# A change to a kernel

A Trainium2 kernel in raw Bass. Each change is traced through the code before it is run; then its result is given, and at the end why.

## The inputs

From the reference program:

~~~python
D_MODEL = 1024
BATCH = 1
SEQ = 512
DEPTH = 1
GRID_W = 64
POOL_WINDOWS = (2, 4, 8, 16)
POOL_WIDTH = D_MODEL // 2
POOL_GROUP = POOL_WIDTH // len(POOL_WINDOWS)
ATTN_HEADS = 8
HEAD_DIM = (D_MODEL // 2) // ATTN_HEADS
ATTN_WIDTH = ATTN_HEADS * HEAD_DIM
MIX_WIDTH = POOL_WIDTH + ATTN_WIDTH
WIN_ROWS_MAX = 8
WIN_COLS = 16
N_EXPERTS = 16
EC_CAPACITY = 2
D_EXPERT = 2 * D_MODEL
PLE_DIM = 256
RMS_EPS = 1e-6
DEPTH_2 = 2
N_A_LAYERS = DEPTH_2 // 2
N_B_LAYERS = DEPTH_2 - N_A_LAYERS
EPS = 1e-6
CHUNK = 128
A_WIDTH = 2 * D_MODEL
A_GROUP_WIDTH = 256
A_GROUPS = A_WIDTH // A_GROUP_WIDTH
HEAD_DIM_2 = 128
DILATED_GROUPS = ((128, 1), (512, 4), (2048, 16))
N_GROUPS = len(DILATED_GROUPS)
Q_HEADS_PER_GROUP = D_MODEL // HEAD_DIM_2
KV_HEADS_PER_GROUP = 2
Q_PER_KV = Q_HEADS_PER_GROUP // KV_HEADS_PER_GROUP
N_Q_HEADS = N_GROUPS * Q_HEADS_PER_GROUP
N_KV_HEADS = N_GROUPS * KV_HEADS_PER_GROUP
B_WIDTH = Q_HEADS_PER_GROUP * HEAD_DIM_2
BAND = 128
def setup_inputs(seed=0):
    out = dict(first_inputs(seed))
    for name, value in second_inputs(seed + 1).items():
        if name != "x":
            out[name + "_2"] = value
    return out
def setup_inputs(seed=0):
    import zlib
    import numpy as np
    out = dict(_drawn_inputs(seed))
    spreads = {}
    factors = {'norm_mix': 4.053,
     'pool_scale': 4.054,
     'q_norm': 8.0,
     'k_norm': 8.0,
     'rpb': 5.334,
     'norm_ffn': 4.328,
     'norm_ple': 8.0,
     'norm_ple_post': 6.953,
     'a_ada_b_2': 8.0,
     'a_norm_g_2': 6.822,
     'a_sgu_g_2': 8.0,
     'a_b_spatial_2': 8.0,
     'kv_ada_b_2': 8.0,
     'kv_norm_g_2': 8.0,
     'k_norm_g_2': 8.0,
     'b_ada_b_2': 8.0,
     'b_norm_g_2': 8.0,
     'b_q_norm_g_2': 8.0}
    for name, (base, spread) in spreads.items():
        noise = np.random.default_rng([zlib.crc32(name.encode()), seed]).standard_normal(out[name].shape)
        drawn = base * np.exp(spread * noise) if base else spread * noise
        out[name] = __import__('jax').numpy.asarray(drawn.astype(out[name].dtype))
    for name, factor in factors.items():
        out[name] = (out[name] * factor).astype(out[name].dtype)
    return out
~~~

## The kernel

This version passes the check below. Parts that the changes do not touch are left out, as marked.

~~~python
from contextlib import ExitStack
import numpy as np
import concourse.bass as bass
from concourse import mybir
P = 128
D = 1024
KD = D // P
S = 512
NT = S // P
HD1, H1 = 64, 8
ROWS, COLS = 8, 64
WIN = 16
NE, CAP, F = 16, 64, 2048
# ... lines 14 to 20 left out
ADDS = 8 * (NE + 1)
# ... lines 22 to 24 left out
AX = mybir.AxisListType
# ... lines 26 to 35 left out
def grid_constants():
    i = np.arange(P)
    ident = np.eye(P, dtype=np.float32)
# ... lines 39 to 54 left out
        kc = (np.concatenate([16 * k + np.arange(16) for k in kts]))
# ... lines 56 to 67 left out
def bass_kernel(nc, a, out):
# ... lines 69 to 75 left out
    with ExitStack() as ctx:
        base = (nc.sbuf_base + 31) // 32 * 32
        def at(name, kb, shape, dt=F32):
            return nc.alloc_sbuf_tensor_at(name, shape, dt, offset=base + int(kb * 1024))
        X = at("x_res", 0, [P, NT, D])
# ... lines 81 to 90 left out
        XNORM = (_bh, _ah, _bh, _bh, _q2, _q2)
        FULL = [at(f"full{i}", 144 + 2 * i, [P, S]) for i in range(2)]
        SQ = [at(f"square{i}", 148 + 2 * i, [P, S]) for i in range(2)]
# ... lines 94 to 116 left out
        GROW = at("gain_row", 152, [P, D])
# ... lines 118 to 124 left out
        WR = at("w_router_sb", 194.5, [P, KD, P // 4])
# ... lines 126 to 128 left out
        VV = at("v_rows", 152, [P, NT, 2 * D])
# ... lines 130 to 151 left out
        CE = at("const_early", 201, [P, 3 * P + CAP])
# ... lines 153 to 157 left out
        ident, blocks64, jmod = CE[:, 0:P], CE[:, P:2 * P], CE[:, 2 * P:3 * P]
# ... lines 159 to 162 left out
        SS, MS, STD, RSTD = st(0, 4), st(4, 4), st(8, 4), st(12, 4)
# ... lines 164 to 183 left out
        def spread(ap, n):
            return bass.AP(ap.tensor, ap.offset, [list(ap.ap[0]), list(ap.ap[1]), [0, n]])
# ... lines 186 to 189 left out
        stream, n_of, before = [], {"W": [], "A": []}, {}
# ... lines 191 to 226 left out
        W_AV = []
# ... lines 228 to 247 left out
        order, fills, count = [], {}, {"act": 0, "dve": 0, "lo": 0, "head": 0, "o": 0}
        ring, holder = [0], {}
        def note(key, eng, at_bank=None):
            count[eng] += 1
            if at_bank is None:
                at_bank = ring[0]
                ring[0] = (at_bank + 1) % 8
            fills[key] = (len(order), eng, count[eng], at_bank, holder.get(at_bank))
            holder[at_bank] = key
            order.append(key)
        def note_norm(k):
            if k == 5:
                count["lo"] += KD
                return
            for kc in range(KD):
                if k == 0 and kc == 6:
# ... lines 264 to 272 stand in the diff
        ITEMS1 = [(c, t) for c in range(H1 // 2) for t in range(NT)]
        N1 = len(ITEMS1)
        def ended_in(i):
# ... lines 276 to 283 left out
        for i in range(N1 + 1):
# ... lines 285 to 296 left out
            if j is not None:
# ... lines 298 to 300 left out
        ring[0] = 0
        for g in range(4):
            note(("pool", g), "lo")
# ... lines 304 to 313 stand in the diff
                note(("proj", h, t), "act")
        note(("pos_t",), "dve")
        COUNT_BEFORE_E = dict(count)
        ring[0] = 0
        holder.clear()
        note_norm(2)
# ... lines 320 to 328 stand in the diff
            if h == 1:
                note(("ada", 2, 0), "dve")
                note(("ada", 2, 1), "dve")
# ... lines 332 to 419 left out
        def bank(key):
            return PS[fills[key][3]]
        def fill_no(key):
            return fills[key][0] + 1
        PS = [ctx.enter_context(nc.psum_tensor(f"bank{i}", [P, 512], F32)) for i in range(8)]
        def sem(name):
            return ctx.enter_context(nc.semaphore(name))
        loaded = [sem(f"slab_loaded{i}") for i in range(RING)]
        hi_ready, lo_ready = sem("w_hi_ready"), sem("w_lo_ready")
        half_used, e_used = sem("first_slab_used"), sem("expert_slab_used")
        e_loaded = [sem(f"expert_loaded{i}") for i in range(RING_E)]
        place_free = sem("expert_place_free")
        filled = sem("bank_filled")
        f_hi, f_lo = sem("split_hi"), sem("split_lo")
        freed = {"act": sem("bank_read_by_act"), "dve": sem("bank_read_by_dve"), "lo": f_lo,
                 "head": sem("head_scaled"), "o": sem("outputs_copied")}
        ada_fold = sem("ada_folded")
        s_const, s_rows, s_x = sem("consts_loaded"), sem("rows_loaded"), [sem(f"x_loaded{t}") for t in range(NT)]
        s_wins, s_ga, s_wp, s_cnt = sem("windows_loaded"), sem("gate_a_bias"), sem("w_pool_loaded"), sem("counts_loaded")
        s_rpb, s_pad, s_bias = sem("rpb_loaded"), sem("rpb_zeroed"), sem("bias_loaded")
        s_init, s_cols, s_csil, s_cexp = sem("dve_init"), sem("cols_ready"), sem("c_silu"), sem("c_exp")
        n_sq, n_ms, n_sqrt, n_rstd, n_xn, n_xa = (sem(x) for x in ("norm_sq", "norm_ms", "norm_sqrt", "norm_rstd", "norm_x", "norm_x_act"))
        h_sq, h_rec = sem("head_sq"), sem("head_rec")
        p_step = sem("pool_step")
# ... lines 444 to 449 stand in the diff
        v_silu, v_xg, v_xe, v_st, v_ht, v_y = (sem(x) for x in ("e_silu", "e_rows", "e_chosen", "e_sel_t", "e_hidden_t", "e_y"))
        d_selg, d_sel, d_cur, d_hid, d_add = (sem(x) for x in ("e_selg", "e_sel", "e_cur", "e_hidden", "e_added"))
        g_small, s_ws, s_bs, s_gb = sem("gmlp_step"), sem("w_spatial_loaded"), [sem("b_spatial0"), sem("b_spatial1")], sem("gate_b_bias")
        c_step, c_exp = sem("merge_step"), sem("merge_exp")
        c_mid, d_own, d_dil = sem("merge_sum"), sem("diagonals_own"), sem("diagonals_dilated")
        kv_full, b_full = sem("kv_norm_scaled"), sem("b_norm_scaled")
        used_by, halves = {}, [0]
        def tm_used(ws, key):
            halves[0] += 1
            used_by[ws[0]] = (half_used, halves[0])
# ... lines 460 to 491 left out
        def e_last(kb):
            return NE * SLABS_E - RING_E + E_PLACES.index(kb) + 1
        def raw3(n, k):
            return RAW[slot(n)][:, :].rearrange("p (k n) -> p k n", k=k)
        def tile_of(ap, g, t):
# ... lines 497 to 503 stand in the diff
            if k in BY_BOTH and t % 2:
# ... lines 505 to 511 stand in the diff
            return ap[:, ::-1].rearrange("p (c r) -> p c r", r=ROWS)
        def to_order(ap, g):
            return ap if g == 0 else ap.rearrange("p (i r) -> p r i", r=NT)
# ... lines 515 to 524 left out
        def pair2(u):
            d, t, h = PAIRS[u]
            keys = [(1, t), (2, t)] if d else [(0, t - 1), (0, t)] if t else [(0, t)]
            return d, t, h, keys, len(keys) * P
        slopes = [2.0 ** (-8.0 * (i + 1) / (NG * H2)) for i in range(NG * H2)]
        LGX = at("logits_x", 193.5, [P, NT, NE])
        FSM = at("ffn_small2", 194, [P, 64])
        RMX, RSM, RRC = FSM[:, 0:4], FSM[:, 4:8], FSM[:, 8:12]
# ... lines 533 to 536 left out
        e_sq, v_sq, g_act, x_mul, s_ada, zeroed, g_mul = sem("e_sq"), sem("v_sq"), sem("gmlp_act"), sem("x_mul"), sem("ada_scaled"), sem("zeroed"), sem("gated_values")
# ... lines 538 to 631 left out
        def _(pool):
# ... lines 633 to 649 left out
            for g in range(4):
# ... lines 651 to 674 left out
                nc.gpsimd.tensor_tensor(mean, cur[:, 8:8 + S], CNT[:, :], ALU.mult).then_inc(p_step, 1)
                n += 1
                pool.wait_ge(p_step, n)
                nc.gpsimd.tensor_tensor(UP[:, g, 8:8 + S], mean, UP[:, g, 8:8 + S],
                                        ALU.subtract).then_inc(p_step, 1)
# ... lines 680 to 682 left out
        def _(pe):
            mm = nc.tensor.matmul
            at_fill = [0]
            def begin(key, ends_next=True):
                if ends_next:
                    ends(key)
                before_ = fills[key][4]
                if before_ is not None:
                    pe.wait_ge(freed[fills[before_][1]], fills[before_][2])
                return bank(key)
            def ends(key):
                assert order[at_fill[0]] == key, (order[at_fill[0]], key)
# ... lines 695 to 710 stand in the diff
                        pe.wait_ge(s_rows, 16 * (len(COL_ROWS) + 2))
                        b = begin(("cols",))
                        nc.tensor.transpose(b[:, 0:NCOL], ROWS_IN[0:NCOL, :], ident[0:NCOL, 0:NCOL]).then_inc(filled, 1)
# ... lines 714 to 716 left out
            def fm_chunk(w, c, key, ah, al, f0=None):
                hi, lo = slab_ready(w)
                b = begin(key)
                for kc in range(KD):
                    if f0 is not None:
                        pe.wait_ge(f_lo, f0 + kc + 1)
                    cols = slice(kc * 256 + c * P, kc * 256 + (c + 1) * P)
                    mm(b[:, :], hi[:, cols], ah[:, kc, :], start=(kc == 0), stop=False)
# ... lines 725 to 737 stand in the diff
                            if f0 is not None and t == 0:
                                pe.wait_ge(f_lo, f0(kc))
                            a_hi, a_lo = ah[:, kc, t * P:(t + 1) * P], al[:, kc, t * P:(t + 1) * P]
                            r = slice(k * 512, (k + 1) * 512)
                            first, final = s == 0 and k == 0, s == 1 and k == 3
                            mm(b[:, :], a_hi, hi[:, r], start=first, stop=False)
                            mm(b[:, :], a_hi, lo[:, r], start=False, stop=False)
                            last = mm(b[:, :], a_lo, hi[:, r], start=False, stop=final)
                        if s == 1:
                            ends(keys[t])
                            last.then_inc(filled, 1)
                    if s == 0:
                        last.then_inc(half_used, 1)
                        if between is not None:
                            between()
            def from_lo(f0):
                return lambda kc: f0 + kc + 1
            def head_squares(key, j, ones_ap, sq=None):
                pe.wait_ge(h_sq, j + 1)
                b = begin(key)
                mm(b[:, :], ones_ap, SQ[j % 2 if sq is None else sq][:, :], start=True, stop=True).then_inc(filled, 1)
# ... lines 759 to 793 left out
            for i in range(N1 + 1):
# ... lines 795 to 821 left out
                if i:
                    pe.wait_ge(freed["act"], fills[("a1t", i - 1, 1)][2])
                    b = begin(("ot1", c), ends_next=False) if tr == 0 else bank(("ot1", c))
                    for k, kt in enumerate(kts):
                        for x in range(2):
                            last = mm(b[x * HD1:(x + 1) * HD1, tr * P:(tr + 1) * P],
                                      V1[:, kt, (2 * c + x) * HD1:(2 * c + x + 1) * HD1],
                                      PT1[x][:, k * P:(k + 1) * P], start=(k == 0), stop=(k == len(kts) - 1),
                                      skip_group_check=True)
                    if tr == NT - 1:
                        ends(("ot1", c))
                        last.then_inc(filled, 1)
            def pooled_products():
                pe.wait_ge(s_wp, 16)
                for g in range(4):
# ... lines 837 to 846 stand in the diff
                        b = begin(("pt", c))
                        for t in range(NT):
# ... lines 849 to 866 stand in the diff
            b = begin(("aff_t",))
            for t in range(NT):
                last = nc.tensor.transpose(b[0:NE, t * P:(t + 1) * P], AFF[:, t, 0:NE], ident)
            last.then_inc(filled, 1)
            pe.wait_ge(f_lo, 18)
            hi, lo = slab_ready(W_PROJ)
            for h in range(2):
                for t in range(NT):
                    b = begin(("proj", h, t))
# ... lines 876 to 882 left out
            pe.wait_ge(k_step, 5 + 16 + 3)
# ... lines 884 to 915 left out
            def expert_out(place, i):
                q, half = i // 2, i % 2
                for k in range(2):
                    for x in range(2):
                        r = slice(k * D + x * 512, k * D + (x + 1) * 512)
                        last = mm(PS[4][HALF[x], :], HT[:, 2 * q + k, HALF[half]], WE[place][:, r],
                                  start=(i == 0 and k == 0), stop=(i == 7 and k == 1), skip_group_check=True)
                last.then_inc(e_used, 1)
            def combine(t, base_):
                if t:
                    pe.wait_ge(d_add, base_ + 2 * t)
                for x in range(2):
                    mm(PS[6 + x][:, :], SELT[HALF[x], t * P:(t + 1) * P], Y[HALF[x], :], start=True, stop=True
                       ).then_inc(m_c, 1)
            pe.sem_inc(m_s, 1)
            pe.wait_ge(freed["act"], COUNT_BEFORE_E["act"])
# ... lines 932 to 937 stand in the diff
            with pe.Fori(0, NE) as e:
                for n in range(SLABS_E):
                    place = n % RING_E
# ... lines 941 to 954 left out
                    if n == 9:
                        pe.wait_ge(d_add, e * 8 + 8)
# ... lines 957 to 967 left out
            pe.wait_ge(v_st, NE + 1)
            pe.wait_ge(v_y, NE + 1)
            pe.wait_ge(v_xe, NE + 1)
            for t in range(NT):
                for x in range(2):
                    mm(PS[2 * t + x][:, :], SELT[HALF[x], t * P:(t + 1) * P], Y[HALF[x], :], start=True, stop=True
                       ).then_inc(m_c, 1)
# ... lines 975 to 987 stand in the diff
                    ada_rows(2, ACC2)
                if h == 3:
                    ada_cols(3, ACC2)
# ... lines 991 to 1073 left out
            for u in range(NU + 1):
                if u < NU:
                    d, t, h, keys, n = pair2(u)
# ... lines 1077 to 1096 left out
                if u:
                    d, t, h, keys, n = pair2(u - 1)
# ... lines 1099 to 1126 left out
            for h in range(H2):
                pe.wait_ge(d_own, NT * (h + 1))
                pe.wait_ge(d_dil, NT * (h + 1))
                b = begin(("comb", h))
                for d in range(2):
                    for t in range(NT):
                        last = mm(tile_of(b[:, :], d, t), O2[d][:, h, t, :], DG[h % 2][:, d * NT + t, :],
                                  start=(d == 0 and t == 0), stop=(d == 1), skip_group_check=True)
                last.then_inc(filled, 1)
                for _ in range(Z_STEPS[h]):
                    chunk_step(("z", 6 + z_step // KD), z_step % KD)
# ... lines 1138 to 1144 stand in the diff
                act.dma_start(X[:, t, :], a["x"][0, t * P:(t + 1) * P, :]).then_inc(s_x[t], 16)
            act.dma_start(raw3(0, KD), stream[0][0]).then_inc(loaded[0], 16)
            split_at, f = [0], [0]
            def split_upto(w_last):
                while split_at[0] <= w_last:
                    w = split_at[0]
                    n = n_of["W"][w]
                    act.wait_ge(loaded[slot(n)], 16 * (n // RING + 1))
                    if w >= 2:
                        act.wait_ge(*used_by[w - 2])
                    nc.scalar.copy(WHI[w % 2][:, :], RAW[slot(n)][:, :]).then_inc(hi_ready, 1)
                    split_at[0] += 1
            def take(key):
                act.wait_ge(filled, fill_no(key))
                return bank(key)
            def stats(k, x_ready):
                for t in range(NT):
                    act.wait_ge(*x_ready(t))
                    nc.scalar.activation(XNORM[k][:, t, :], X[:, t, :], ACT.Square, accum_out=SS[:, t:t + 1]
                                         ).then_inc(n_sq, 1)
                    act.wait_ge(n_ms, small_step(k, t))
                    nc.scalar.activation(STD[:, t:t + 1], MS[:, t:t + 1], ACT.Sqrt).then_inc(n_sqrt, 1)
            def square_row(k, t, junk):
                nc.scalar.activation(junk, X[:, t, :], ACT.Square, accum_out=SS[:, t:t + 1]).then_inc(n_sq, 1)
            def roots(k):
                act.wait_ge(n_ms, small_step(k, 0))
                nc.scalar.activation(STD[:, :], MS[:, :], ACT.Sqrt).then_inc(n_sqrt, 1)
# ... lines 1172 to 1196 left out
            def head_std(key, j, width, reader=None, at_full=None):
# ... lines 1198 to 1200 left out
                nc.scalar.activation(FULL[j % 2 if at_full is None else at_full][:, :], b[:, :], ACT.Sqrt, bias=EPSC,
                                     scale=1.0 / width).then_inc(freed["act"], 1)
            def ot1_hi(c):
                split_hi(("ot1", c), BH[:, 4 + c, :].rearrange("p (r c) -> p c r", r=ROWS), in_ap=from_grid)
            def attention1():
                for i in range(N1 + 1):
# ... lines 1207 to 1223 left out
                    if i < N1:
                        n = item1(i)[4]
                        for x in range(2):
# ... lines 1227 to 1229 left out
                            nc.scalar.activation(sp, sp, ACT.Exp, bias=NM[x], scale=-1.0, accum_out=RS[j % 4]).then_inc(a_exp, 1)
# ... lines 1231 to 1248 left out
            for t in range(NT):
                nc.scalar.copy(V1[:, t, :], take(("v", t))[:, :]).then_inc(freed["act"], 1)
# ... lines 1251 to 1256 left out
            for g in range(4):
                split_hi(("pool", g), BH[:, g, :], mul=pcol("pool_scale", g))
            split_upto(W_OUT[0][1] + 1)
# ... lines 1260 to 1277 stand in the diff
            for t in range(NT):
                act.wait_ge(freed["act"], fills[("proj", 1, t)][2])
                if t:
                    act.wait_ge(e_sq, t)
                nc.scalar.activation(JUNK[:, :], E_[:, t, :], ACT.Square, accum_out=ESS[:, t:t + 1]).then_inc(e_sq, 1)
# ... lines 1283 to 1286 left out
            def rows_in(n):
                act.wait_ge(m_x, n)
                nc.scalar.copy(XG[:, :], PS[5][:, :]).then_inc(v_xg, 1)
            def chosen_out(n):
                act.wait_ge(m_xt, n)
                nc.scalar.copy(XE[:, :, :], PS[6][:, :].rearrange("p (c j) -> p c j", c=KD // 2)).then_inc(v_xe, 1)
            rows_in(1)
            chosen_out(1)
            with act.Fori(0, NE) as e:
# ... lines 1296 to 1299 left out
                nc.scalar.copy(SELT[:, :], PS[7][:, :]).then_inc(v_st, 1)
                rows_in(e + 2)
                for h in range(2):
                    act.wait_ge(m_h, e * 2 + (h + 1))
                    nc.scalar.copy(HT[:, 4 * h:4 * h + 4, :], PS[h][:, :].rearrange("p (c j) -> p c j", c=4)
                                   ).then_inc(v_ht, 1)
                chosen_out(e + 2)
                act.wait_ge(e_used, e * SLABS_E + SLABS_E)
# ... lines 1308 to 1316 stand in the diff
            for h in range(2):
                split_upto(W_PGATE[h][1] + 1)
                for t in range(NT):
                    i = 4 * h + t
# ... lines 1321 to 1339 stand in the diff
                split_upto(W_AV[h][1] + 1)
                for t in range(NT):
                    part = VV[:, t, h * 512:(h + 1) * 512]
                    nc.scalar.activation(part, take(("av", h, t))[:, :], ACT.Gelu_apprx_tanh).then_inc(freed["act"], 1)
# ... lines 1344 to 1346 left out
                    nc.scalar.activation(SQ[n % 2][:, :], part, ACT.Square, accum_out=SSV[:, 4 * t + h:4 * t + h + 1]
# ... lines 1348 to 1352 left out
            for g in range(8):
# ... lines 1354 to 1358 left out
                if g == 4:
                    act.wait_ge(x_upd, 16)
                for c in range(2):
# ... lines 1362 to 1364 left out
                    nc.scalar.activation(SQ[c][:, :], b[:, :], ACT.Silu).then_inc(freed["act"], 1)
# ... lines 1366 to 1407 left out
            for u in range(NU + 1):
# ... lines 1409 to 1426 left out
                if u < NU:
                    d, t, h, keys, n = pair2(u)
# ... lines 1429 to 1442 left out
            def dilated_diagonals(h):
                for t in range(NT):
                    nc.scalar.activation(DG[h % 2][:, NT + t, :], ident, ACT.Identity,
                                         scale=NM12[:, t * H2 + h:t * H2 + h + 1]).then_inc(d_dil, 1)
# ... lines 1447 to 1465 left out
        def _(dve):
            split_at, f = [0], [0]
            tt, ts, stt = nc.vector.tensor_tensor, nc.vector.tensor_scalar, nc.vector.scalar_tensor_tensor
            folded = []
            def fold(i):
                n, b_ = n_of["A"][i], i // 4
                part = raw3(n, 2)
# ... lines 1473 to 1475 left out
                if i % 4 == 0 and b_ not in (0, 2):
                    dve.wait_ge(filled, fill_no(("ada", b_ - 1) if b_ > 3 or b_ == 1 else ("ada", 2, 1)))
                dve.wait_ge(loaded[slot(n)], 16 * (n // RING + 1))
                for k in range(2):
                    c = CSIL[:, 2 * (i % 4) + k:2 * (i % 4) + k + 1]
                    if i % 4 == 0 and k == 0:
                        ts(acc[:, :], part[:, k, :], c, None, ALU.mult).then_inc(ada_fold, 1)
# ... lines 1483 to 1487 left out
            def split_upto(w_last):
                while split_at[0] <= w_last:
                    w = split_at[0]
                    while len(folded) < len(ada_src) and n_of["A"][len(folded)] < n_of["W"][w]:
                        fold(len(folded))
                    dve.wait_ge(hi_ready, w + 1)
                    tt(WLO[w % 2][:, :], RAW[slot(n_of["W"][w])][:, :], WHI[w % 2][:, :].bitcast(F32),
                       ALU.subtract).then_inc(lo_ready, 1)
                    split_at[0] += 1
            def take(key):
                dve.wait_ge(filled, fill_no(key))
                return bank(key)
            def norm_tile(k, t):
                i, one = small_step(k, t), slice(t, t + 1)
                dve.wait_ge(n_sq, 4 * k + t + 1)
                ts(MS[:, one], SS[:, one], 1.0 / D, EPS, ALU.mult, ALU.add).then_inc(n_ms, 1)
# ... lines 1504 to 1521 stand in the diff
                    norm_tile(k, t - 1)
                if t == NT - 1:
                    norm_tile(k, t)
            def split_full(hi, lo, sem_, value, view=None):
                src = FULL[f[0] % 2][:, :]
                if view is not None:
# ... lines 1528 to 1531 left out
                tt(lo, src, hi.bitcast(F32), ALU.subtract).then_inc(f_lo, 1)
                f[0] += 1
            def split_lo(key, hi, lo, view=lambda x: x, mul=1.0):
                assert fills[key][2] == f[0] + 1, key
                dve.wait_ge(f_hi, f[0] + 1)
                stt(out=view(lo), in0=bank(key)[:, :], scalar=mul, in1=view(hi.bitcast(F32)), op0=ALU.mult,
                    op1=ALU.subtract).then_inc(f_lo, 1)
# ... lines 1539 to 1542 left out
            def norm_split(k):
                for kc in range(KD):
                    split_full(AH[:, kc, :], AL[:, kc, :], freed["act"], fills[("norm", k, kc)][2])
# ... lines 1546 to 1566 left out
            def ada_gate(b_, gate, s_bias_):
                dve.wait_ge(s_bias_, 16)
                for h in range(2):
                    b = take(("ada", b_, h))
                    part = gate[:, h * 512:(h + 1) * 512]
                    tt(part, b[:, :], part, ALU.add).then_inc(freed["dve"], 1)
            def gated_out(keys, gate, norm=None):
                for key in keys:
# ... lines 1575 to 1582 left out
                    part = X[:, t, h * 512:(h + 1) * 512]
# ... lines 1584 to 1626 left out
            for i in range(N1 + 1):
# ... lines 1628 to 1632 left out
                for x in range(2):
                    if i < N1:
# ... lines 1635 to 1637 left out
                        if i >= 2:
                            dve.wait_ge(filled, fill_no(("a1t", i - 2, x)))
# ... lines 1640 to 1654 left out
            split_upto(W_OUT[0][1])
            nc.vector.memset(WR[:, :, :], 0.0).then_inc(s_wz, 1)
            nc.vector.tensor_reduce(FOLD[:, :], ident.rearrange("p (j e) -> p e j", j=4)[:, 0:NE, :], AX.X, ALU.add
# ... lines 1658 to 1682 stand in the diff
            nc.vector.reciprocal(RRC, RSM).then_inc(k_step, 1)
            dve.wait_ge(k_step, 4)
            tt(AFF[:, :, 0:NE], LGX[:, :, :], spread(RRC, NE), ALU.mult).then_inc(k_step, 1)
            nc.vector.tensor_copy(WORK[0][:, :], take(("aff_t",))[0:NE, :]).then_inc(freed["dve"], 1)
            dve.wait_ge(freed["dve"], fills[("aff_t",)][2])
            n = 5
            for r in range(CAP // 8):
                nc.vector.max(M8, WORK[r % 2][:, :]).then_inc(k_step, 1)
                n += 1
                dve.wait_ge(k_step, n)
                nc.vector.match_replace(WORK[(r + 1) % 2][:, :], M8, WORK[r % 2][:, :], -1.0).then_inc(k_step, 1)
                n += 1
                dve.wait_ge(k_step, n)
            ts(MASK[:, :], WORK[0][:, :], 0.0, None, ALU.is_lt).then_inc(k_step, 1)
            dve.wait_ge(k_step, n + 1)
            nc.vector.tensor_tensor_scan(WORK[1][:, :], ONEROW, MASK[:, :], 0.0, ALU.mult, ALU.add).then_inc(k_step, 1)
            dve.wait_ge(k_step, n + 2)
            tt(RANK[:, :], WORK[1][:, :], MASK[:, :], ALU.mult).then_inc(k_step, 1)
# ... lines 1701 to 1710 left out
            def add_combined(j, base_, ps):
                t, h = j // 2, j % 2
                dve.wait_ge(m_c, base_ + (j + 1))
                part = X[:, t, h * 512:(h + 1) * 512]
                tt(part, part, ps[:, :], ALU.add).then_inc(d_add, 1)
            dve.sem_inc(d_selg, 1)
            with dve.Fori(0, NE) as e:
# ... lines 1718 to 1724 left out
                for t in range(NT):
                    last = ts(SELG[:, t, :], jmod, POSC[:, t:t + 1], AFFC[:, t:t + 1], ALU.is_equal, ALU.mult)
# ... lines 1727 to 1732 left out
                for h in range(2):
                    dve.wait_ge(v_silu, e * 2 + (h + 1))
                    r = slice(h * 512, (h + 1) * 512)
# ... lines 1736 to 1747 stand in the diff
            nc.vector.reciprocal(ERSTD, ERSTD).then_inc(k_step, 1)
            dve.wait_ge(k_step, 26)
            dve.wait_ge(s_grow, 32)
            for t in range(NT):
                stt(out=E_[:, t, :], in0=E_[:, t, :], scalar=ERSTD[:, t:t + 1], in1=GROW[:, :],
                    op0=ALU.mult, op1=ALU.mult).then_inc(k_step, 1)
            for h in range(2):
                split_upto(W_PGATE[h][1] + 1)
                for t in range(NT):
                    i = 4 * h + t
                    dve.wait_ge(k_step, 27 + t)
                    dve.wait_ge(freed["act"], fills[("pgate", h, t)][2])
                    r = slice(h * 512, (h + 1) * 512)
# ... lines 1761 to 1766 stand in the diff
            for i in range(2):
# ... lines 1768 to 1779 stand in the diff
                    ada_gate(2, GATE_A, s_ga)
                if h == 3:
                    ada_out(3)
            dve.wait_ge(v_sq, 16)
            nc.vector.tensor_reduce(SS, SSV.rearrange("p (t h) -> p t h", h=4), AX.X, ALU.add).then_inc(g_small, 1)
            dve.wait_ge(g_small, 1)
            ts(MS, SS, 1.0 / (2 * D), EPS, ALU.mult, ALU.add).then_inc(g_small, 1)
            dve.wait_ge(v_sq, 17)
            nc.vector.reciprocal(RSTD, STD).then_inc(g_small, 1)
            for g in range(8):
                split_upto(W_AZ[g])
                if g == 0:
                    dve.wait_ge(g_small, 3)
                    for t in range(NT):
                        ts(VV[:, t, :], VV[:, t, :], RSTD[:, t:t + 1], None, ALU.mult).then_inc(g_small, 1)
                split_upto(W_AZ[g] + 1)
                for c in range(2):
                    dve.wait_ge(g_act, 2 * g + c + 1)
                    dve.wait_ge(freed["act"], fills[("az", g, c)][2])
                    tt(SQ[c][:, :], bank(("au", g, c))[:, :], SQ[c][:, :], ALU.mult).then_inc(freed["dve"], 1)
                dve.wait_ge(s_bs[g % 2], 16 * (g // 2 + 1))
                for c in range(2):
                    b = take(("am", g, c))
                    y = FULL[f[0] % 2][:, :]
                    dve.wait_ge(f_lo, f[0] - 1)
# ... lines 1805 to 1842 left out
            for u in range(NU + 2):
# ... lines 1844 to 1847 left out
                if u < NU:
                    d, t, h, keys, n = pair2(u)
# ... lines 1850 to 1930 left out
~~~

## The check

Each version is built for the chip and then run in the instruction-level simulator with its race detector on. The run must end, and the outputs must be finite and agree with the reference within bounds. A version can fail by a data race, a semaphore race, a deadlock, NaN or inf, wrong values, a read of memory that it has not written, or a refusal by the build. The simulator fills memory that was never written with NaN and refuses most reads of bytes that still belong to an earlier tile.

## Change 1, to the kernel above

~~~diff
--- before.py
+++ after.py
@@ -264,9 +264,6 @@
                     note(("cols",), "dve")
                 note(("norm", k, kc), "lo" if k in (0, 2) else "act")
                 count["lo"] += k in (3, 4, 5)
-            if k == 1:
-                note(("logits",), "act")
-                note(("logits_t",), "dve")
         note_norm(0)
         HEADS1 = (4, 5, 8, 9, 6, 7, 10, 11)
         BEHIND = (6, 7, 10, 11, 0, 1, 2, 3)
@@ -304,10 +301,14 @@
         for h in range(2):
             for t in range(NT):
                 note(("wout", h, t), "dve")
+                for u in ((), (0,), (1,), (2, 3))[t] if h else ():
+                    note(("turn", u, 0), "act")
+                    note(("turn", u, 1), "dve")
             if h == 0:
                 for c in range(2):
                     note(("pt", c), "lo")
-        note_norm(1)
+        note(("logits",), "act")
+        note(("logits_t",), "dve")
         note(("aff_t",), "dve")
         for h in range(2):
             for t in range(NT):
@@ -320,9 +321,9 @@
         for h in range(2):
             for t in range(NT):
                 note(("pgate", h, t), "act")
+        note_norm(3)
         for i in range(2):
             note(("ws", i), "dve")
-        note_norm(3)
         for h in range(4):
             for t in range(NT):
                 note(("av", h, t), "act")
@@ -444,6 +445,7 @@
         a_nm, a_exp, a_rr, a_nrm = sem("neg_max"), sem("exp_done"), sem("row_rec"), sem("probabilities")
         s_grow, s_late, s_wr, s_p, s_wz = sem("gain_row"), sem("late_loaded"), sem("router_loaded"), sem("p_loaded"), sem("router_padded")
         r_used, k_step, k_exp = sem("router_step"), sem("topk_step"), sem("router_exp")
+        s_lgt, s_xr, s_shift = sem("logits_turned"), sem("rows_rooted"), sem("logits_shifted")
         x_upd = sem("x_updated")
         s_store = sem("stored")
         m_x, m_xt, m_s, m_h, m_c = (sem(x) for x in ("e_gathered", "e_chosen_turned", "e_sel_turned", "e_hidden_turned", "e_combined"))
@@ -497,7 +499,7 @@
             if g == 0:
                 return ap[:, t * P:(t + 1) * P]
             return ap.rearrange("p (i r) -> p r i", r=NT)[:, t, :]
-        JOINT, UNSCALED, BY_BOTH = (3,), (), (3,)
+        JOINT, UNSCALED, BY_BOTH = (1, 2), (2,), ()
         def small_step(k, t):
             return sum(1 if j in JOINT else NT for j in range(k)) + (1 if k in JOINT else t + 1)
         def rows_scaled(k, t):
@@ -505,7 +507,7 @@
                 return n_xa, t // 2 + 1
             per = [0 if j in UNSCALED else 2 if j in BY_BOTH else NT for j in range(k)]
             return n_xn, sum(per) + (t // 2 if k in BY_BOTH else t) + 1
-        XT4, LGT = [FULL[0][:, :], FULL[1][:, :], SQ[0][:, :], SQ[1][:, :]], FULL[0][:, :]
+        XT4, LGT = [FULL[0][:, :], FULL[1][:, :], SQ[0][:, :], SQ[1][:, :]], at("logits_turned", 130, [P, S])
         def grid_tile(b, t):
             return b[:, :].rearrange("p (c r) -> p r c", r=ROWS)[:, 2 * t:2 * t + 2, :]
         def from_grid(ap):
@@ -695,16 +697,17 @@
                 at_fill[0] += 1
             def norm(k):
                 banks = []
-                for chunks in (range(0, 6), range(6, KD)):
-                    if k == 2:
-                        pe.wait_ge(d_add, ADDS - 2 if chunks[0] == 0 else ADDS)
+                for chunks in (range(0, 4), range(4, KD)) if k == 2 else (range(0, 6), range(6, KD)):
                     for t in range(NT):
-                        pe.wait_ge(*rows_scaled(min(k, 4), t))
+                        if k == 2:
+                            pe.wait_ge(d_add, ADDS - 8 + max(chunks[-1] + 1, 2 * t + 2))
+                        else:
+                            pe.wait_ge(*rows_scaled(min(k, 4), t))
                         for kc in chunks:
                             if t == 0:
                                 banks.append(begin(("norm", k, kc)))
                             last = nc.tensor.transpose(grid_tile(banks[kc], t) if k == 0 else banks[kc][:, t * P:(t + 1) * P],
-                                                       XNORM[k][:, t, kc * P:(kc + 1) * P], ident)
+                                                       (X if k == 2 else XNORM[k])[:, t, kc * P:(kc + 1) * P], ident)
                             if t == NT - 1:
                                 last.then_inc(filled, 1)
                     if k == 0 and chunks[0] == 0:
@@ -725,13 +728,15 @@
                     mm(b[:, :], hi[:, cols], al[:, kc, :], start=False, stop=False)
                     last = mm(b[:, :], lo[:, cols], ah[:, kc, :], start=False, stop=(kc == KD - 1))
                 last.then_inc(filled, 1)
-            def tm_unit(ws, keys, ah, al, f0=None, halves=(0, 1), between=None):
+            def tm_unit(ws, keys, ah, al, f0=None, halves=(0, 1), between=None, ahead=None):
                 banks = []
                 for s in range(2):
                     hi, lo = slab_ready(ws[s])
                     for t in range(NT):
                         if s == 0:
                             banks.append(begin(keys[t], ends_next=False))
+                        elif ahead is not None:
+                            ahead(t)
                         b = banks[t]
                         for k in range(4):
                             kc = 4 * halves[s] + k
@@ -837,10 +842,21 @@
                     pe.wait_ge(p_step, POOL_STEPS[g])
                     b = begin(("pool", g))
                     mm(b[:, :], WP[:, g, :], UP[:, g, 8:8 + S], start=True, stop=True).then_inc(filled, 1)
+            def turn_rows(t):
+                pe.wait_ge(*rows_scaled(1, t))
+                for x in range(2):
+                    b = begin(("turn", t, x))
+                    for k in range(4):
+                        last = nc.tensor.transpose(b[:, k * P:(k + 1) * P], XNORM[1][:, t, (4 * x + k) * P:(4 * x + k + 1) * P],
+                                                   ident)
+                    last.then_inc(filled, 1)
+            def turn_first_rows(t):
+                if t >= 2:
+                    turn_rows(t - 2)
             for h in range(2):
                 tm_unit(W_OUT[h], [("wout", h, t) for t in range(NT)], BH, BL,
                         (lambda kc: 13 + kc if kc < 4 else 5 + kc) if h == 0 else None, (1, 0),
-                        pooled_products if h == 0 else None)
+                        pooled_products if h == 0 else None, turn_first_rows if h else None)
                 if h == 0:
                     pe.wait_ge(s_p, 16)
                     for c in range(2):
@@ -849,18 +865,26 @@
                             last = nc.tensor.transpose(b[:, t * P:(t + 1) * P], PTOK[:, t, c * P:(c + 1) * P], ident)
                         last.then_inc(filled, 1)
             pe.wait_ge(s_wr, 16)
-            norm(1)
-            lg = begin(("logits",))
-            for kc in range(KD):
-                pe.wait_ge(freed["act"], fills[("norm", 1, kc)][2])
-                part = slice(kc % 4 * 32, (kc % 4 + 1) * 32)
-                last = mm(lg[part, :], WR[:, kc, :], XT4[kc % 4], start=(kc < 4), stop=(kc >= 4), skip_group_check=True)
-                if kc < 4:
-                    last.then_inc(r_used, 1)
-            last.then_inc(filled, 1)
-            pe.wait_ge(freed["act"], fills[("logits",)][2])
+            turn_rows(2)
+            for t in range(NT):
+                if t == 2:
+                    turn_rows(3)
+                if t == 0:
+                    lg = begin(("logits",), ends_next=False)
+                pe.wait_ge(freed["act"], fills[("turn", t, 0)][2])
+                pe.wait_ge(freed["dve"], fills[("turn", t, 1)][2])
+                for kc in range(KD):
+                    part = slice(kc % 4 * 32, (kc % 4 + 1) * 32)
+                    last = mm(lg[part, t * P:(t + 1) * P], WR[:, kc, :], XT4[t % 2 * 2 + kc // 4][:, kc % 4 * P:(kc % 4 + 1) * P],
+                              start=(kc < 4), stop=(kc >= 4), skip_group_check=True)
+                last.then_inc(r_used if t < NT - 1 else filled, 1)
+            ends(("logits",))
             b = begin(("logits_t",))
             for t in range(NT):
+                if t == 0:
+                    pe.wait_ge(s_lgt, 1)
+                if t == NT - 1:
+                    pe.wait_ge(freed["act"], fills[("logits",)][2])
                 last = mm(b[:, t * NE:(t + 1) * NE], LGT[:, t * P:(t + 1) * P], FOLD[:, :], start=True, stop=True)
             last.then_inc(filled, 1)
             pe.wait_ge(k_step, 5)
@@ -932,6 +956,7 @@
             pe.wait_ge(freed["dve"], COUNT_BEFORE_E["dve"])
             pe.wait_ge(zeroed, 2)
             pe.wait_ge(d_sel, 1)
+            pe.wait_ge(s_xr, NT)
             gather()
             pe.wait_ge(v_xg, 1)
             turn_chosen()
@@ -975,13 +1000,13 @@
             norm(2)
             for h in range(2):
                 tm_unit(W_PGATE[h], [("pgate", h, t) for t in range(NT)], AH, AL, from_lo(18) if h == 0 else None)
+            norm(3)
             pe.wait_ge(s_ws, 16)
             for i in range(2):
                 b = begin(("ws", i))
                 for g in range(4):
                     last = nc.tensor.transpose(b[:, g * P:(g + 1) * P], WS_IN[:, 4 * i + g, :], ident)
                 last.then_inc(filled, 1)
-            norm(3)
             for h in range(4):
                 tm_unit(W_AV[h], [("av", h, t) for t in range(NT)], AH, AL, from_lo(26) if h == 0 else None)
                 if h == 1:
@@ -1138,7 +1163,7 @@
                     z_step += 1
             for h in range(2):
                 tm_unit(W_BO[h], [("bo", h, t) for t in range(NT)], BH, BL, from_lo(66) if h == 0 else None)
-        JUNK = at("junk", 148, [P, D])
+        JUNK = at("junk", 197, [P, D])
         @block.scalar
         def _(act):
             for t in range(NT):
@@ -1260,18 +1285,33 @@
             for c in range(2):
                 split_hi(("pt", c), PH[:, c, :])
             split_upto(W_OUT[1][1] + 1)
-            stats(1, lambda t: (freed["dve"], fills[("wout", 1, t)][2]))
+            def turned_rows(t):
+                if t == 0:
+                    act.wait_ge(f_lo, f[0])
+                if t >= 2:
+                    act.wait_ge(r_used, t - 1)
+                nc.scalar.copy(XT4[t % 2 * 2], take(("turn", t, 0))[:, :]).then_inc(freed["act"], 1)
+            for t in range(NT):
+                act.wait_ge(freed["dve"], fills[("wout", 1, t)][2])
+                if t:
+                    act.wait_ge(n_sq, 4 + t)
+                square_row(1, t, JUNK[:, :])
+                if t:
+                    turned_rows(t - 1)
+            turned_rows(NT - 1)
+            roots(1)
+            lg = bank(("logits",))
+            act.wait_ge(r_used, NT - 1)
+            nc.scalar.copy(LGT[:, 0:3 * P], lg[:, 0:3 * P]).then_inc(s_lgt, 1)
+            act.wait_ge(filled, fill_no(("logits",)))
+            nc.scalar.copy(LGT[:, 3 * P:S], lg[:, 3 * P:S]).then_inc(freed["act"], 1)
             tables(ACT.Exp)
-            for kc in range(KD):
-                b = take(("norm", 1, kc))
-                if kc == 0:
-                    act.wait_ge(f_lo, f[0])
-                if kc >= 4:
-                    act.wait_ge(r_used, kc - 3)
-                nc.scalar.copy(XT4[kc % 4], b[:, :]).then_inc(freed["act"], 1)
-            nc.scalar.copy(LGT, take(("logits",))[:, :]).then_inc(freed["act"], 1)
-            act.wait_ge(freed["dve"], fills[("logits_t",)][2])
+            act.wait_ge(s_shift, 1)
             nc.scalar.activation(LGX[:, :, :], LGX[:, :, :], ACT.Exp).then_inc(k_exp, 1)
+            act.wait_ge(n_rstd, small_step(1, 0))
+            for t in range(NT):
+                act.wait_ge(filled, fill_no(("turn", t, 1)))
+                nc.scalar.activation(XNORM[1][:, t, :], XNORM[1][:, t, :], ACT.Identity, scale=RSTD[:, t:t + 1]).then_inc(s_xr, 1)
             for h in range(2):
                 for t in range(NT):
                     nc.scalar.copy(E_[:, t, h * 512:(h + 1) * 512], take(("proj", h, t))[:, :]).then_inc(freed["act"], 1)
@@ -1308,9 +1348,12 @@
                 nc.scalar.copy(Y[:, :], PS[4][:, :]).then_inc(v_y, 1)
             tables(ACT.Sqrt)
             split_upto(W_PGATE[0][0])
-            stats(2, lambda t: (d_add, 8 * NE + 2 * t + 2))
             norm_hi(2)
             split_upto(W_PGATE[0][1])
+            act.wait_ge(d_add, ADDS)
+            for t in range(NT):
+                square_row(2, t, XNORM[2][:, t, :])
+            roots(2)
             act.wait_ge(k_step, 25)
             nc.scalar.activation(ERSTD, ESS, ACT.Sqrt).then_inc(k_exp, 1)
             tables(ACT.Sigmoid)
@@ -1321,19 +1364,13 @@
                     b = take(("pgate", h, t))
                     if i >= 2:
                         act.wait_ge(x_upd, i - 1)
-                    nc.scalar.activation(SQ[i % 2][:, :], b[:, :], ACT.Sigmoid).then_inc(freed["act"], 1)
-                    if h == 1 and t:
-                        act.wait_ge(x_upd, 4 + t)
-                        square_row(3, t - 1, XNORM[3][:, t - 1, :])
+                    if i == 0:
+                        act.wait_ge(n_rstd, small_step(2, 0))
+                    nc.scalar.activation(SQ[i % 2][:, :], b[:, :], ACT.Sigmoid, scale=RSTD[:, t:t + 1]).then_inc(freed["act"], 1)
             tables(ACT.Sqrt)
-            act.wait_ge(x_upd, 8)
-            square_row(3, NT - 1, XNORM[3][:, NT - 1, :])
-            roots(3)
-            act.wait_ge(n_rstd, small_step(3, 0))
-            for t in (1, 3):
-                nc.scalar.activation(XNORM[3][:, t, :], X[:, t, :], ACT.Identity, scale=RSTD[:, t:t + 1]).then_inc(n_xa, 1)
+            split_upto(W_AV[0][1])
+            stats(3, lambda t: (x_upd, 4 + t + 1))
             norm_full(3)
-            split_upto(W_AV[0][1])
             tables(ACT.Gelu_apprx_tanh)
             n = 0
             for h in range(4):
@@ -1504,18 +1541,12 @@
                 dve.wait_ge(n_sqrt, i)
                 nc.vector.reciprocal(RSTD[:, one], STD[:, one]).then_inc(n_rstd, 1)
                 dve.wait_ge(n_rstd, i)
-                if k == 1:
-                    if t == 0:
-                        dve.wait_ge(s_grow, 16)
-                    stt(out=XNORM[k][:, t, :], in0=X[:, t, :], scalar=RSTD[:, one], in1=GROW[:, :],
-                        op0=ALU.mult, op1=ALU.mult).then_inc(n_xn, 1)
-                else:
-                    ts(XNORM[k][:, t, :], X[:, t, :], RSTD[:, one], None, ALU.mult).then_inc(n_xn, 1)
-            def small_steps(k):
-                i = small_step(k, 0)
+                ts(XNORM[k][:, t, :], X[:, t, :], RSTD[:, one], None, ALU.mult).then_inc(n_xn, 1)
+            def means(k):
                 dve.wait_ge(n_sq, 4 * k + NT)
                 ts(MS[:, :], SS[:, :], 1.0 / D, EPS, ALU.mult, ALU.add).then_inc(n_ms, 1)
-                dve.wait_ge(n_sqrt, i)
+            def reciprocals(k):
+                dve.wait_ge(n_sqrt, small_step(k, 0))
                 nc.vector.reciprocal(RSTD[:, :], STD[:, :]).then_inc(n_rstd, 1)
             def norm_behind(k, t):
                 if t:
@@ -1658,25 +1689,42 @@
                                     ).then_inc(s_wz, 1)
             for g in range(4):
                 split_lo(("pool", g), BH[:, g, :], BL[:, g, :], mul=pcol("pool_scale", g))
+            def turned_rows(t):
+                if t >= 2:
+                    dve.wait_ge(r_used, t - 1)
+                nc.vector.tensor_copy(XT4[t % 2 * 2 + 1], take(("turn", t, 1))[:, :]).then_inc(freed["dve"], 1)
             for h in range(2):
                 split_upto(W_OUT[h][1] + 1)
                 for t in range(NT):
                     part = X[:, t, h * 512:(h + 1) * 512]
                     tt(part, part, take(("wout", h, t))[:, :], ALU.add).then_inc(freed["dve"], 1)
+                    if h == 0 and t == 0:
+                        dve.wait_ge(s_grow, 16)
+                    dve.wait_ge(freed["dve"], fills[("wout", h, t)][2])
+                    r = slice(h * 512, (h + 1) * 512)
+                    last = tt(XNORM[1][:, t, r], part, GROW[:, r], ALU.mult)
                     if h == 1:
-                        norm_behind(1, t)
+                        last.then_inc(n_xn, 1)
+                        if t:
+                            turned_rows(t - 1)
                 if h == 0:
                     for c in range(2):
                         split_lo(("pt", c), PH[:, c, :], PL[:, c, :])
+            means(1)
+            turned_rows(NT - 1)
+            reciprocals(1)
             split_upto(W_PROJ)
             nc.vector.memset(POS[:, :, :], 0.0).then_inc(k_step, 1)
             for x in (Y[:, :], SELT[:, :]):
                 nc.vector.memset(x, 0.0).then_inc(zeroed, 1)
             b = take(("logits_t",))
             lg = b[:, 0:NT * NE].rearrange("p (t e) -> p t e", e=NE)
-            nc.vector.tensor_reduce(RMX, lg, AX.X, ALU.max).then_inc(k_step, 1)
+            dve.wait_ge(n_rstd, small_step(1, 0))
+            tt(LGX[:, :, :], lg, spread(RSTD, NE), ALU.mult).then_inc(freed["dve"], 1)
+            dve.wait_ge(freed["dve"], fills[("logits_t",)][2])
+            nc.vector.tensor_reduce(RMX, LGX[:, :, :], AX.X, ALU.max).then_inc(k_step, 1)
             dve.wait_ge(k_step, 2)
-            tt(LGX[:, :, :], lg, spread(RMX, NE), ALU.subtract).then_inc(freed["dve"], 1)
+            tt(LGX[:, :, :], LGX[:, :, :], spread(RMX, NE), ALU.subtract).then_inc(s_shift, 1)
             dve.wait_ge(k_exp, 1)
             nc.vector.tensor_reduce(RSM, LGX[:, :, :], AX.X, ALU.add).then_inc(k_step, 1)
             dve.wait_ge(k_step, 3)
@@ -1736,12 +1784,11 @@
                     tt(HR[:, r], GSIL[:, r], PS[2 + h][:, :], ALU.mult).then_inc(d_hid, 1)
             for j in range(8):
                 add_combined(j, 8 * NE, PS[j])
-                if j in (3, 5, 7):
-                    norm_tile(2, j // 2 - 1)
             split_upto(W_PGATE[0][0])
-            norm_tile(2, NT - 1)
             norm_lo(2)
             split_upto(W_PGATE[0][1])
+            means(2)
+            reciprocals(2)
             dve.wait_ge(e_sq, 4)
             ts(ESS, ESS, 1.0 / D, EPS, ALU.mult, ALU.add).then_inc(k_step, 1)
             dve.wait_ge(k_exp, 2)
@@ -1761,6 +1808,10 @@
                     tt(SQ[i % 2][:, :], SQ[i % 2][:, :], E_[:, t, r], ALU.mult).then_inc(x_mul, 1)
                     dve.wait_ge(x_mul, i + 1)
                     tt(X[:, t, r], X[:, t, r], SQ[i % 2][:, :], ALU.add).then_inc(x_upd, 1)
+                    if h == 1:
+                        norm_behind(3, t)
+            split_upto(W_AV[0][1])
+            norm_split(3)
             dve.wait_ge(s_late, 32)
             ts(QGS, QGS, QG2, None, ALU.mult).then_inc(s_cols, 1)
             tril = CL[:, 4 * P:5 * P]
@@ -1768,12 +1819,6 @@
                 b = take(("ws", i))
                 tt(WST[:, 4 * i:4 * i + 4, :], b[:, :].rearrange("p (g t) -> p g t", g=4), repeat(tril, 4),
                    ALU.mult).then_inc(freed["dve"], 1)
-            small_steps(3)
-            dve.wait_ge(n_rstd, small_step(3, 0))
-            for t in (0, 2):
-                ts(XNORM[3][:, t, :], X[:, t, :], RSTD[:, t:t + 1], None, ALU.mult).then_inc(n_xn, 1)
-            norm_split(3)
-            split_upto(W_AV[0][1])
             for h in range(4):
                 split_upto(W_AV[h][1] + 1)
                 if h == 2:
~~~

### Trace

1. Hunks in order.
- Notes: ("logits",) and ("logits_t",) leave `note_norm`; eight "turn" fills join the wout loop; `note_norm(3)` moves before "ws".
- New semaphores `s_lgt`, `s_xr`, `s_shift`.
- `JOINT, UNSCALED, BY_BOTH = (1, 2), (2,), ()`; LGT moves to its own tensor at 130 KiB.
- PE: `norm(2)` transposes X itself; `tm_unit` gains `ahead`; `turn_rows`; logits become per token tile; the gather waits `s_xr`; norm(3) precedes ws.
- JUNK goes from 148 to 197.
- ACT: per-row squares with `turned_rows`, `roots(1)`, LGT copied in two parts, XNORM[1] scaled in place, norm 2 rescaled through the Sigmoid scale, `stats(3)`.
- DVE: gain rows, `turned_rows`, `means`/`reciprocals`, LGX scaling, `norm_behind(3, t)`, ws moved.

2. Does the PE order match `order`? Notes for h=1: wout0, wout1, turn0, wout2, turn1, wout3, turn2, turn3, logits. On PE, `ahead` runs at s=1 before each t: t=0 and t=1 add nothing, t=2 issues turn 0, t=3 issues turn 1. After the unit come turn 2, logits begun with `ends_next=False`, turn 3 at t=2, then `ends(("logits",))`. The orders agree, so the assertion holds.

3. Banks, with `ring[0] = 0`: pool 0-3, wout(0) 4-7, pt 0-1, wout(1,0) 2, wout(1,1) 3, turn0 4,5, wout(1,2) 6, turn1 7,0, wout(1,3) 1, turn2 2,3, turn3 4,5, logits 6, logits_t 7. Each previous holder has a `freed` count. DVE frees wout1, turn(0,1), wout2, turn(1,1), wout3, turn(2,1), turn(3,1), logits_t, which is the noted order. ACT frees turn(0..3,0), then logits. Both counts agree.

4. Do the turns deadlock? DVE at t=3 increments `n_xn` before `turned_rows(2)`, which needs `r_used` 1. PE gives that after logits t=0, which needs only turn 0 copied and bank 6 freed by wout(1,2). Turn 3 needs `n_xn` 8, already given. Its copy waits `r_used` 2, given after t=1. Every wait is met.

5. Counts: `rows_scaled(1, t)` is 4+t+1, and for k=3 it is 8+t+1. `small_step(1,0)` = 5, `small_step(2,0)` = 6, `small_step(3,t)` = 7+t. DVE and ACT produce MS, STD and RSTD steps 5, 6, then 7 to 10. `means(1)` waits `n_sq` 8 and `means(2)` 12. These agree.

6. Is XT4 overwritten early? Tiles t and t+2 share a pair. `r_used >= t - 1` for t=2 is 1, after all eight products of t=0; for t=3 it is 2. The layout `XT4[t % 2 * 2 + kc // 4]` matches turn x = kc // 4. Within bank 6, `start=(kc < 4)` at a new t clears written-bits of old columns, but their sums are complete and the Trainium skill's PSUM page says data stays. The values are right.

7. Who touches bank 6 while the last tile's products write it? PE: `last.then_inc(r_used if t < NT - 1 else filled, 1)`, so after t=2 `r_used` is 3. PE then runs t=3, gated by `freed["act"]` for turn (3,0) and `freed["dve"]` for turn (3,1), and writes `lg[part, 384:512]` in all four quadrants. ACT: `turned_rows(NT - 1)` satisfies that `freed["act"]`, then `roots(1)`, then `act.wait_ge(r_used, NT - 1)` and `nc.scalar.copy(LGT[:, 0:3 * P], lg[:, 0:3 * P])`. That copy reads the same bank on 128 partitions.

8. Does anything order the two? The ACT copy waits only for `r_used` 3, which precedes the t=3 products. PE's t=3 waits are met by ACT instructions before the copy and by DVE's own copy. `s_lgt` is awaited by PE only at logits_t, after t=3. So neither side waits for the other. The bytes are disjoint (columns 0:384 against 384:512), but the Trainium skill's PSUM page states that a TensorE write and a ScalarE read on one bank × quadrant collide even at disjoint columns, and that guarding must go by bank and quadrant. On timing, both become ready near the moment turn 3 is copied and t=2 ends, with only a [128, 4] Sqrt on ACT in between; eight products against a 384-column copy overlap readily. The bank conflict stands.

9. The old code read logits only after `take(("logits",))`, behind `filled`. The second copy still waits `filled`; only the first one runs early.

10. `norm(2)`: bank kc is free after add j = kc. Chunks 0-3 wait max(4, 2t+2) beyond 128, chunks 4-7 wait 136. X tile t needs 2t+2. Both are covered. ACT's squares wait `ADDS`, and DVE updates X only after `n_sq` 12 through `means(2)`.

11. Could pgate and `norm_behind(3, t)` deadlock? DVE at h=1, t=1 gives `x_upd` 6, then waits `n_sq` 13. ACT's i=7 needs `x_upd` 6, then it goes to `split_upto(W_AV[0][1])` and `stats(3)` tile 0, which needs 5. The slab wait depends on PE and on stream lines left out. RSTD tile t-1 is rewritten after the sigmoid that read it, because DVE waited `freed["act"]` for pgate(1,t). No cycle is seen.

12. `s_xr`: ACT scales XNORM[1] after `filled` of turn (t,1) and after `n_rstd` 5; PE gathers after `s_xr` 4. LGX: DVE scales it, waits on `freed["dve"]`, reduces, then `s_shift` releases the Exp. Both chains are ordered. Neighbours of LGT at 130 and JUNK at 197-201 are in left-out lines; CE begins at 201, so JUNK ends exactly there.

13. Weighing: the counts, order and arithmetic close. The unordered access is ACT's first LGT copy from bank 6 against PE's t=3 logits products in that bank. It is expected to be reported first as a PSUM bank conflict; the remaining doubt is whether disjoint columns count in the check.

Verdict before the run: it fails with a data race (chance of passing: 23 in 100).

### Result

The version failed with a data race.

~~~text
PsumBankConflict: PSUM bank conflict (core 0): PE WRITE(bank6) and the earlier Activation READ(bank6) both use PSUM bank 6, partitions 0-31, and nothing orders them: the earlier instruction is Activation instruction #143 and engine PE is only synchronized with Activation instructions through #141.
Prior Instruction I-7010 : ACT TensorCopy wait:S[router_step]>=3 out=[dt.float32@logits_turned_160_set:[[512, 128], [1, 384]]] in=[dt.float32@bank6_set:[[512, 128], [1, 384]]]  update:S[logits_turned]++1
Current Instruction I-1957 :  PE Matmult wait:S[bank_read_by_dve]>=47 out=[dt.float32@bank6_set+384:[[512, 32], [1, 128]]] in=[dt.float32@square0_79_set:[[512, 128], [1, 128]], dt.float32@w_router_sb_118_set:[[256, 128], [1, 32]]] start_tensor_calc=True stop_tensor_calc=False tile_size=(128, 32) tile_position=(0, 0) 
~~~

## Trying a fix

Steps 7 and 8 found it: Activation #143 is the first `LGT` copy, behind `router_step` >= 3; the PE Matmult at `bank6_set+384` starts tile 3 behind `bank_read_by_dve` >= 47. PE must wait for `s_lgt` there, which keeps the copy in two parts.

~~~diff
--- before.py
+++ after.py
@@ -874,4 +874,6 @@
                 pe.wait_ge(freed["act"], fills[("turn", t, 0)][2])
                 pe.wait_ge(freed["dve"], fills[("turn", t, 1)][2])
+                if t == NT - 1:
+                    pe.wait_ge(s_lgt, 1)
                 for kc in range(KD):
                     part = slice(kc % 4 * 32, (kc % 4 + 1) * 32)
~~~

The copy follows tile 2 through `r_used` 3, and tile 3 now follows the copy through `s_lgt`. No cycle arises: turn 3 is filled before tile 2, and `roots(1)` needs only squares and `means(1)`. The later wait at logits_t becomes redundant. The remaining risk is a fault the stop hid: the moved `JUNK`, or `split_upto(W_AV[0][1])` ahead of `stats(3)`, whose slab loads rest on left-out lines. Chance of passing: 77 in 100.

The patched version passed the check.

The run confirms that, with the `s_lgt` wait before tile 3, PE's last products follow the first `LGT` copy; the patched version was not run on a chip. The fault is cured. Given up is the overlap of that copy with tile 3's products; the copy stays in two parts. The `s_lgt` wait at `logits_t` is now redundant and could go. What the try says of `JUNK` and the slab loads rests on left-out lines; the passing run showed no fault there.

## Why change 1 failed

The deciding rule, in the Trainium skill's PSUM page, is that a TensorE write and a ScalarE read of one bank and quadrant must be ordered even at disjoint columns. Before the change, `take(("logits",))` placed the only read after the whole fill. By that page, a chip reports error 1004 if the two coincide, and the read mostly returns wrong data.

The trace in hindsight. The verdict before the run was right. Steps 7 and 8 decided it, and the failing run settles the doubt in step 13: disjoint columns do count in the check.

One phrase in step 4 is too narrow: the logits of t=0 need more than "only turn 0 copied and bank 6 freed by wout(1,2)". PE first issues `turn_rows(2)`, which waits for `n_xn` 7 and for banks 2 and 3, freed by wout(1,0) and wout(1,1). DVE has given all of these before its `turned_rows(2)`, so the finding of no deadlock there stands.

Step 11 rested partly on left-out slab and stream lines, and step 12 left the neighbours of LGT at 130 and JUNK at 197 open for the same reason. The patched version keeps both addresses and the slab order, and it passed.

To carry over. When a PSUM read is moved ahead of a fill's end to take finished columns early, check that the remaining matmul writes to that bank and quadrant are ordered against it, since disjoint columns do not separate them.
